# A change to a kernel

A Trainium2 kernel in Tile for eight cores. Each change is traced through the code before it is run; then its result is given, and at the end why.

## The inputs

From the reference program:

~~~python
D_MODEL = 1024
BATCH = 1
SEQ = 512
DEPTH = 2
CHUNK = 64
N_META = 16
SSM_GROUP = 16
SSM_GROUPS = D_MODEL // SSM_GROUP
SSM_STATE = 64
SSM_DT_MIN = 1e-3
SSM_DT_MAX = 1e-1
N_HEADS = 16
N_KV_HEADS = 4
HEAD_DIM = 64
Q_PER_KV = N_HEADS // N_KV_HEADS
WINDOW = 128
WINDOW_CHUNKS = WINDOW // CHUNK
QKV_DIM = (N_HEADS + 2 * N_KV_HEADS) * HEAD_DIM
D_FF = -(-8 * D_MODEL // (3 * 256)) * 256
RMS_EPS = 1e-5
NEG_INF = -1e30
kernel_name = "interleaved_s5_swa_sink_hybrid"
_drawn_inputs = setup_float32
def setup_float32(seed: int = 0) -> dict:
    key = jax.random.key(0)
    ks = jax.random.split(key, 24)
    n_ssm = (DEPTH + 1) // 2
    n_att = DEPTH // 2
    f32 = jnp.float32
    nrm = lambda k, shape, s: jax.random.normal(k, shape, f32) * s
    n_idx = jnp.arange(SSM_STATE, dtype=f32)
    return {
        "x": nrm(ks[0], (BATCH, SEQ, D_MODEL), 1.0),
        "meta_tokens": nrm(ks[1], (N_META, D_MODEL), 1.0),
        "ln_mix": 1.0 + nrm(ks[2], (DEPTH, D_MODEL), 0.02),
        "ln_ffn": 1.0 + nrm(ks[3], (DEPTH, D_MODEL), 0.02),
        "ssm_lam_re": -0.5 + nrm(ks[4], (n_ssm, SSM_GROUPS, SSM_STATE), 0.01),
        "ssm_lam_im": math.pi * n_idx[None, None, :] + nrm(ks[5], (n_ssm, SSM_GROUPS, SSM_STATE), 0.01),
        "ssm_log_dt": jax.random.uniform(ks[6], (n_ssm, SSM_GROUPS), f32,
                                         minval=math.log(SSM_DT_MIN), maxval=math.log(SSM_DT_MAX)),
        "ssm_b_re": nrm(ks[7], (n_ssm, SSM_GROUPS, SSM_STATE, SSM_GROUP), (2 * SSM_GROUP) ** -0.5),
        "ssm_b_im": nrm(ks[8], (n_ssm, SSM_GROUPS, SSM_STATE, SSM_GROUP), (2 * SSM_GROUP) ** -0.5),
        "ssm_c_re": nrm(ks[9], (n_ssm, SSM_GROUPS, SSM_GROUP, SSM_STATE), SSM_STATE ** -0.5),
        "ssm_c_im": nrm(ks[10], (n_ssm, SSM_GROUPS, SSM_GROUP, SSM_STATE), SSM_STATE ** -0.5),
        "ssm_d": nrm(ks[11], (n_ssm, D_MODEL), 1.0),
        "ssm_w_glu_a": nrm(ks[12], (n_ssm, D_MODEL, D_MODEL), D_MODEL ** -0.5),
        "ssm_w_glu_b": nrm(ks[13], (n_ssm, D_MODEL, D_MODEL), D_MODEL ** -0.5),
        "attn_w_qkv": nrm(ks[14], (n_att, D_MODEL, QKV_DIM), D_MODEL ** -0.5),
        "attn_b_qkv": nrm(ks[15], (n_att, QKV_DIM), 0.02),
        "attn_sinks": nrm(ks[16], (n_att, N_HEADS), 0.5),
        "attn_w_o": nrm(ks[17], (n_att, N_HEADS * HEAD_DIM, D_MODEL), (N_HEADS * HEAD_DIM) ** -0.5),
        "attn_b_o": nrm(ks[18], (n_att, D_MODEL), 0.02),
        "ffn_w_gate": nrm(ks[19], (DEPTH, D_MODEL, D_FF), D_MODEL ** -0.5),
        "ffn_w_up": nrm(ks[20], (DEPTH, D_MODEL, D_FF), D_MODEL ** -0.5),
        "ffn_w_down": nrm(ks[21], (DEPTH, D_FF, D_MODEL), D_FF ** -0.5),
        "ln_f": 1.0 + nrm(ks[22], (D_MODEL,), 0.02),
    }
def setup_float32(seed=0):
    import zlib
    import numpy as np
    out = dict(_drawn_inputs(seed))
    spreads = {}
    factors = {'ln_mix': 5.061,
     'ln_ffn': 2.93,
     'ssm_lam_re': 64.0,
     'attn_b_qkv': 2.863,
     'attn_sinks': 64.0,
     'attn_b_o': 19.821,
     'ln_f': 7.964}
    for name, (base, spread) in spreads.items():
        noise = np.random.default_rng([zlib.crc32(name.encode()), seed]).standard_normal(out[name].shape)
        drawn = base * np.exp(spread * noise) if base else spread * noise
        out[name] = __import__('jax').numpy.asarray(drawn.astype(out[name].dtype))
    for name, factor in factors.items():
        out[name] = (out[name] * factor).astype(out[name].dtype)
    return out
def setup_inputs():
    return {k: jnp.asarray(v).astype(jnp.bfloat16) for k, v in setup_float32(0).items()}
~~~

## The kernel

This version passes the check below. Parts that the changes do not touch are left out, as marked.

~~~python
import math
import concourse.bass as bass
from concourse import mybir
ALL = ("core_a", "core_b", "hbm")
G8 = [list(range(8))]
BF = mybir.dt.bfloat16
F32 = mybir.dt.float32
HF = mybir.dt.float16
AF = mybir.ActivationFunctionType
OP = mybir.AluOpType
AX = mybir.AxisListType
D = 1024
T = 8
NCH = 66
HALF = ((0, 34), (34, 32))
TOK = ((0, 272), (272, 256))
FT = ((0, 128), (128, 128), (256, 96))
EPS = 1e-5
MAGIC = 12582912.0
def input_shard_spec():
    return {
        "x": (None, None, ALL),
        "meta_tokens": (None, ALL),
        "ln_mix": (None, ALL),
        "ln_ffn": (None, ALL),
        "ssm_lam_re": (None, ALL, None),
        "ssm_lam_im": (None, ALL, None),
        "ssm_log_dt": (None, ALL),
        "ssm_b_re": (None, ALL, None, None),
        "ssm_b_im": (None, ALL, None, None),
        "ssm_c_re": (None, ALL, None, None),
        "ssm_c_im": (None, ALL, None, None),
        "ssm_d": (None, ALL),
        "ssm_w_glu_a": (None, None, ALL),
        "ssm_w_glu_b": (None, None, ALL),
        "attn_sinks": (None, ALL),
        "attn_w_o": (None, None, ALL),
        "attn_b_o": (None, ALL),
# ... lines 39 to 45 stand in the diff
    shape = list(ap.shape)
    shape[axis] = n
    return ap.to_broadcast(shape)
def kernel(tc, ins, outs):
    nc = tc.nc
    from contextlib import ExitStack
    with ExitStack() as st:
        sb = st.enter_context(tc.sbuf_pool(name="sb", bufs=1))
        wk = st.enter_context(tc.sbuf_pool(name="wk", bufs=2))
        ps = st.enter_context(tc.psum_pool(name="ps", bufs=8))
        build(tc, nc, ins, outs[0], sb, wk, ps)
def build(tc, nc, ins, out, sb, wk, psp):
    pe, ve, ac, po, sy = nc.tensor, nc.vector, nc.scalar, nc.gpsimd, nc.sync
    def S(shape, dt, name):
        return sb.tile(shape, dt, name=name)
    def W(shape, dt, tag, bufs=None):
        return wk.tile(shape, dt, name=tag, tag=tag, **({"bufs": bufs} if bufs else {}))
    def X(shape, dt, name, tag):
        return sb.tile(shape, dt, name=name, tag=tag)
    def P(shape, dt, name):
        return psp.tile(shape, dt, name=name, tag="ps")
    def tt(eng, o, a, b, op):
        return eng.tensor_tensor(out=o, in0=a, in1=b, op=op)
    def ts(eng, o, a, s1, s2, op0, op1=OP.bypass):
        return eng.tensor_scalar(out=o, in0=a, scalar1=s1, scalar2=s2, op0=op0, op1=op1)
    def stt(o, a, s, b, op0, op1):
        return ve.scalar_tensor_tensor(out=o, in0=a, scalar=s, in1=b, op0=op0, op1=op1)
    def act(o, i, f, **k):
        return ac.activation(out=o, in_=i, func=f, **k)
    def mm(o, l, r, start, stop):
        return pe.matmul(o, l, r, start=start, stop=stop)
    xs = S([NCH, T, 128], BF, "xs")
    lam = S([8, 2, 2, 64], BF, "lam")
    ldt = S([128, 8], BF, "ldt")
    braw = S([128, 2, 8, 16], BF, "braw")
    craw = S([128, 2, 2, 64], BF, "craw")
    rows = S([128, 2, 128], BF, "rows")
    cols = S([128, 8], BF, "cols")
    sy.dma_start(out=xs[2:NCH], in_=ins["x"][0].rearrange("(c t) d -> c t d", t=T))
    ac.dma_start(out=xs[0:2], in_=ins["meta_tokens"].rearrange("(c t) d -> c t d", t=T))
    for i, nm in enumerate(("ssm_lam_re", "ssm_lam_im")):
        eng = (sy, ac)[i]
        eng.dma_start(out=lam[:, i], in_=bc(ins[nm][0], 1, 2))
    po.dma_start(out=ldt[:], in_=ins["ssm_log_dt"][0].partition_broadcast(128))
    for i, nm in enumerate(("ssm_b_re", "ssm_b_im")):
        src = ins[nm][0].rearrange("g n p -> n g p")
        (sy, ac)[i].dma_start(out=braw[64 * i:64 * i + 64, 0], in_=src)
        (ac, sy)[i].dma_start(out=braw[64 - 64 * i:128 - 64 * i, 1], in_=src)
    for i, nm in enumerate(("ssm_c_re", "ssm_c_im")):
        src = ins[nm][0].rearrange("g p n -> (g p) n")
        po.dma_start(out=craw[:, 0, i], in_=src)
        po.dma_start(out=craw[:, 1, 1 - i], in_=src)
    po.dma_start(out=rows[:, 0], in_=ins["ln_mix"][0].partition_broadcast(128))
    po.dma_start(out=rows[:, 1], in_=ins["ssm_d"][0].partition_broadcast(128))
    wglu = S([128, 2, 8, 128], BF, "wglu")
# ... lines 101 to 110 stand in the diff
        sy.dma_start(out=wdn[l][:, 0:2], in_=ins["ffn_w_down"][l, 0:256].rearrange("(k p) f -> p k f", p=128))
        sy.dma_start(out=wdn[l][0:96, 2], in_=ins["ffn_w_down"][l, 256:352])
    for i, nm in enumerate(("ssm_w_glu_a", "ssm_w_glu_b")):
        sy.dma_start(out=wglu[:, i], in_=ins[nm][0].rearrange("(k p) f -> p k f", p=128))
    col = lambda ap: ap.unsqueeze(1)
    sy.dma_start(out=cols[:, 0:1], in_=col(ins["ln_ffn"][0]))
    sy.dma_start(out=cols[:, 1:2], in_=col(ins["ln_mix"][1]))
    sy.dma_start(out=cols[:, 2:3], in_=col(ins["ln_ffn"][1]))
    load_ffn(0)
    pid = sy.partition_id()
    wqkv = ins["attn_w_qkv"][0].rearrange("(k p) f -> p k f", p=128)
# ... lines 122 to 140 stand in the diff
                     fill=0.0, base=0, channel_multiplier=1)
    ident = wide[:, 0:128]
    id16 = S([128, 128], HF, "id16")
    po.tensor_copy(id16[:], ident)
    blk = S([128, 128], BF, "blk")
    po.memset(blk[:], 1.0 / D)
    po.affine_select(out=blk[:], in_=blk[:], pattern=[[-16, 8], [0, 16]], compare_op=OP.is_ge,
                     fill=0.0, base=0, channel_multiplier=1)
    po.affine_select(out=blk[:], in_=blk[:], pattern=[[16, 8], [0, 16]], compare_op=OP.is_ge,
                     fill=0.0, base=15, channel_multiplier=-1)
    NK = 82
    kt = S([128, NK], F32, "kt")
    po.iota(kt[:, 0:8], pattern=[[-1, 8]], base=7, channel_multiplier=0, allow_small_or_imprecise_dtypes=True)
    po.iota(kt[:, 8:16], pattern=[[1, 8]], base=1, channel_multiplier=0, allow_small_or_imprecise_dtypes=True)
    po.iota(kt[:, 16:82], pattern=[[8, 66]], base=-8, channel_multiplier=0, allow_small_or_imprecise_dtypes=True)
    onec = S([128, 1], BF, "onec")
    po.memset(onec[:], 1.0 / D)
    one8 = S([8, 128], BF, "one8")
    po.memset(one8[:], 1.0)
    sgn = S([128, 1], F32, "sgn")
    po.memset(sgn[0:64], -1.0)
    po.memset(sgn[64:128], 1.0)
    nsgn = S([128, 1], F32, "nsgn")
    po.memset(nsgn[0:64], 1.0)
    po.memset(nsgn[64:128], -1.0)
    halfpi = S([128, 1], F32, "halfpi")
    po.memset(halfpi[:], math.pi / 2)
    epst = S([128, 1], F32, "epst")
    po.memset(epst[:], EPS)
    colf = S([128, 8], F32, "colf")
    xT = P([128, 8, NCH], BF, "xT")
    xg = S([NCH, 8, T, 16], BF, "xg")
    xv = xs[:].rearrange("c t (g p) -> c g t p", g=8)
    ve.tensor_copy(xg[:, 0:5], xv[:, 0:5])
    ac.copy(xg[:, 5:8], xv[:, 5:8])
    for g in range(8):
        pe.transpose(xT[:, g], xg[:, g].rearrange("c t p -> c (t p)"), wide[0:NCH, 0:NCH])
    sq = S([128, 8, NCH], BF, "sq")
    act(sq[:], xT[:], AF.Square)
    pss = P([128, NCH], F32, "pss")
    for g in range(8):
        mm(pss[:], blk[:], sq[:, g], g == 0, g == 7)
    ss0 = S([128, NCH], F32, "ss0")
    ac.copy(ss0[:], pss[:])
    ss0g = S([128, 8, NCH], F32, "ss0g")
    with tc.collective(replica_groups=G8, shared_outs=[ss0g[:]], sems=1, stream="A") as cc:
        inc = cc.remote_dma_broadcast_einops(ss0g[:], ss0[:], remote_sem=cc.sems[0], repeat="R p f -> S p R f")
        cc.wait_inc(cc.sems[0], inc, acquire=[ss0g[:]])
    h0 = S([128, NCH, T], BF, "h0")
    hT = P([128, T, NCH], BF, "hT")
    for t in range(T):
        pe.transpose(hT[:, t], xs[:, t], wide[0:NCH, 0:NCH])
    ac.copy(h0[:], hT[:].rearrange("p t c -> p c t"))
    plam = P([128, 2, 8], BF, "plam")
    for i in range(2):
        pe.transpose(plam[:, i], lam[:, i], wide[0:8, 0:8])
    lre = S([128, 8], F32, "lre")
    ts(ve, lre[:], plam[:, 0], -1e-4, None, OP.min)
    lim = S([128, 8], F32, "lim")
    ve.tensor_copy(lim[:], plam[:, 1])
    dtt = S([128, 8], F32, "dtt")
    act(dtt[:], ldt[:], AF.Exp)
    f1 = S([128, 8], F32, "f1")
    stt(f1[:], lim[:], 1.0 / (2 * math.pi), dtt[:], OP.mult, OP.mult)
    a1 = S([128, 8], F32, "a1")
    tt(ve, a1[:], lre[:], dtt[:], OP.mult)
    ph = S([128, 8, NK], F32, "ph")
    tt(ve, ph[:], bc(f1[:], 2, NK), bc(kt[:], 1, 8), OP.mult)
    am = S([128, 8, 16], F32, "am")
    tt(ve, am[:], bc(a1[:], 2, 16), bc(kt[:, 0:16], 1, 8), OP.mult)
    mag = S([128, 8, 16], F32, "mag")
    act(mag[:], am[:], AF.Exp)
    rr = S([128, 8, NK], F32, "rr")
    ts(ve, rr[:], ph[:], MAGIC, -MAGIC, OP.add, OP.add)
    tt(ve, ph[:], ph[:], rr[:], OP.subtract)
    stt(rr[:], ph[:], -1.0, ph[:], OP.mult, OP.max)
    sn = S([128, 8, NK], F32, "sn")
    act(sn[:], ph[:], AF.Sin, scale=6.283185)
    cs = S([128, 8, NK], F32, "cs")
    act(cs[:], rr[:], AF.Sin, scale=-6.283185, bias=halfpi[:])
# ... lines 221 to 229 left out
    tt(po, den[:], den[:], t0[:], OP.add)
    ve.reciprocal(den[:], den[:])
# ... lines 232 to 236 left out
    ts(ve, nre[:], Lre[:, :, 8], -1.0, None, OP.add)
# ... lines 238 to 242 left out
    tt(ve, cre[:], cre[:], t1[:], OP.add)
    t2 = S([128, 8], F32, "t2")
    tt(ve, cim[:], nim, qre[:], OP.mult)
    tt(ve, t2[:], nre[:], qim[:], OP.mult)
    tt(ve, cim[:], cim[:], t2[:], OP.subtract)
    gain = rows[:, 0].rearrange("p (g c) -> p g c", g=8)
    BA = S([128, 8, 16], F32, "BA")
    BB = S([128, 8, 16], F32, "BB")
    tt(po, BA[:], braw[:, 0], gain, OP.mult)
    tt(po, BB[:], braw[:, 1], gain, OP.mult)
    ts(po, BB[:], BB[:], sgn[:], None, OP.mult)
    cA = S([128, 8, 16], F32, "cA")
    cB = S([128, 8, 16], F32, "cB")
    u1 = S([128, 8, 16], F32, "u1")
    u2 = S([128, 8, 16], F32, "u2")
    tt(ve, cA[:], BA[:], bc(cre[:], 2, 16), OP.mult)
    tt(ve, u1[:], BB[:], bc(cim[:], 2, 16), OP.mult)
    tt(ve, cA[:], cA[:], u1[:], OP.add)
    tt(ve, cB[:], BB[:], bc(cre[:], 2, 16), OP.mult)
    tt(ve, u2[:], BA[:], bc(cim[:], 2, 16), OP.mult)
    tt(ve, cB[:], cB[:], u2[:], OP.subtract)
    W1 = S([128, 8, T, 16], HF, "W1")
    W2 = S([128, 8, T, 16], HF, "W2")
    tt(ve, W1[:], bc(cA[:], 2, T), bc(Lre[:, :, 0:8], 3, 16), OP.mult)
    tt(ve, W2[:], bc(cB[:], 2, T), bc(Lim[:, :, 0:8], 3, 16), OP.mult)
    pc = P([128, 2, 128], BF, "pc")
    for i in range(2):
        pe.transpose(pc[:, i], craw[:, i], ident)
    CA = S([128, 8, 16], F32, "CA")
    CB = S([128, 8, 16], F32, "CB")
    C16 = S([128, 8, 16], HF, "C16")
    ts(ve, CA[:], pc[:, 0].rearrange("p (g c) -> p g c", g=8), nsgn[:], None, OP.mult)
    ts(ve, CB[:], pc[:, 1].rearrange("p (g c) -> p g c", g=8), -1.0, None, OP.mult)
    po.tensor_copy(C16[:], CA[:])
    Wst = S([128, 8, 128], HF, "Wst")
    Wsw = S([128, 8, 128], HF, "Wsw")
    for hf in range(2):
        pw = P([128, 4, 128], F32, "pw")
        for i in range(4):
            g = hf * 4 + i
            mm(pw[:, i], W1[:, g].rearrange("n t p -> n (t p)"), ident, True, False)
            mm(pw[:, i], W2[:, g].rearrange("n t p -> n (t p)"), ident, False, True)
        gs = slice(hf * 4, hf * 4 + 4)
        ac.copy(Wst[:, gs], pw[:])
        ac.copy(Wsw[:, gs, 0:64], pw[:, :, 64:128])
        ac.mul(out=Wsw[:, gs, 64:128], in_=pw[:, :, 0:64], mul=-1.0)
    pg = P([128, 8, 16], F32, "pgk")
    for g in range(8):
        mm(pg[:, g], W1[:, g].rearrange("n t p -> n (t p)"), C16[:, g], True, False)
        mm(pg[:, g], W2[:, g].rearrange("n t p -> n (t p)"), C16[:, g], False, True)
    K16 = S([128, 8, 16], HF, "K16")
    ac.copy(K16[:], pg[:])
    dg = S([128, 128], F32, "dg")
    tt(po, dg[:], rows[:, 0], rows[:, 1], OP.mult)
    dgr = W([128, 8, T, 16], F32, "vv", 2)
    tt(po, dgr[:], bc(dg[:].rearrange("p (g c) -> p g c", g=8), 2, T),
       bc(ident.rearrange("p (t c) -> p t c", t=T), 1, 8), OP.mult)
    M = S([128, 8, T, 16], HF, "M")
    for hf in range(2):
        pm = P([128, 4, 8, 16], F32, "pm")
        for i in range(4):
            t = hf * 4 + i
            mm(pm[:, i], wide[:, 16 * (7 - t):16 * (7 - t) + 128], K16[:], True, True)
        tsl = slice(hf * 4, hf * 4 + 4)
        tt(ve, M[:, :, tsl], pm[:].rearrange("p t g c -> p g t c"), dgr[:, :, tsl], OP.add)
    E1 = S([128, 8, T, 16], HF, "E1")
    E2 = S([128, 8, T, 16], HF, "E2")
    LreE, LimE = bc(Lre[:, :, 8:16], 3, 16), bc(Lim[:, :, 8:16], 3, 16)
    v1 = W([128, 8, T, 16], F32, "vv", 2)
    v2 = W([128, 8, T, 16], F32, "vv", 2)
    v3 = W([128, 8, T, 16], F32, "vv", 2)
    v4 = W([128, 8, T, 16], F32, "vv", 2)
    tt(ve, v1[:], bc(CA[:], 2, T), LreE, OP.mult)
    tt(po, v2[:], bc(CB[:], 2, T), LimE, OP.mult)
    tt(ve, E1[:], v1[:], v2[:], OP.add)
    tt(po, v3[:], bc(CB[:], 2, T), LreE, OP.mult)
    tt(ve, v4[:], bc(CA[:], 2, T), LimE, OP.mult)
    tt(ve, E2[:], v3[:], v4[:], OP.subtract)
    rate = S([128, 8, 35], F32, "rate")
    po.memset(rate[:], 0.0)
    po.tensor_copy(rate[:, :, 1:35], mag[:, :, 15:16].to_broadcast([128, 8, 34]))
    rateB = S([128, 8, 32], F32, "rateB")
    po.tensor_copy(rateB[:], rate[:, :, 0:32])
    ve.tensor_copy(colf[:], cols[:])
    rs0 = S([128, NCH], F32, "rs0")
    ve.tensor_reduce(out=rs0[:], in_=ss0g[:].rearrange("p r c -> p c r"), axis=AX.X, op=OP.add)
    act(rs0[:], rs0[:], AF.Ln, bias=epst[:])
    act(rs0[:], rs0[:], AF.Exp, scale=-0.5)
    u = S([128, 8, NCH], HF, "u")
    tt(ve, u[:], xT[:], bc(rs0[:], 1, 8), OP.mult)
    carry = None
    gsend = []
    for h in range(2):
        c0, n = HALF[h]
        wd = 35 if h == 0 else 32
        p1 = P([128, 8, wd - 1], F32, "p1")
        p2 = P([128, 8, wd - 1], F32, "p2")
        for g in range(8):
            rhs = u[:, g, c0:c0 + wd - 1]
            mm(p1[:, g], Wst[:, g], rhs, True, True)
            mm(p2[:, g], Wsw[:, g], rhs, True, True)
        cst = cs[:, :, 16 + c0:16 + c0 + wd]
        snt = sn[:, :, 16 + c0:16 + c0 + wd]
        b = S([128, 8, wd], F32, f"b{h}")
        b2 = W([128, 8, wd - 1], F32, "b2")
        s = S([128, 8, wd], F32, f"s{h}")
        tt(ve, b[:, :, 1:wd], p1[:], cst[:, :, 1:wd], OP.mult)
        tt(ve, b2[:], p2[:], snt[:, :, 1:wd], OP.mult)
        tt(ve, b[:, :, 1:wd], b[:, :, 1:wd], b2[:], OP.add)
        if h == 0:
            po.memset(b[:, :, 0:1], 0.0)
        else:
            ve.tensor_copy(b[:, :, 0:1], carry)
        r = rate if h == 0 else rateB
        ve.tensor_tensor_scan(out=s[:].rearrange("p g c -> p (g c)"), data0=r[:].rearrange("p g c -> p (g c)"),
                              data1=b[:].rearrange("p g c -> p (g c)"), initial=0.0, op0=OP.mult, op1=OP.add)
        carry = s[:, :, 34:35] if h == 0 else None
        q1 = S([128, 8, n], HF, f"q1{h}")
        q2 = S([128, 8, n], HF, f"q2{h}")
        tt(ve, q1[:], s[:, :, 0:n], cst[:, :, 0:n], OP.mult)
        tt(ve, q2[:], s[:, :, 0:n], snt[:, :, 0:n], OP.mult)
        gl = S([n, T, 8, 16], HF, f"gl{h}")
        for k in range(2):
            py = P([n, 4, T, 16], F32, "py")
            for i in range(4):
                g = k * 4 + i
                mm(py[:, i], u[:, g, c0:c0 + n], M[:, g], True, False)
                mm(py[:, i], q1[:, g], E1[:, g], False, False)
                mm(py[:, i], q2[:, g], E2[:, g], False, True)
            act(gl[:, :, k * 4:k * 4 + 4].rearrange("p t g c -> p g t c"), py[:], AF.Gelu_apprx_tanh)
        pt = P([128, T, n], HF, "pt")
        for t in range(T):
            pe.transpose(pt[:, t], gl[:, t], id16[0:n, 0:n])
        gs_ = S([128, n, T], HF, f"gs{h}")
# ... lines 377 to 645 stand in the diff
~~~

## The check

Each version is built for the chip and then run in the instruction-level simulator with its race detector on. The run must end, and the outputs must be finite and agree with the reference within bounds. A version can fail by a data race, a semaphore race, a deadlock, NaN or inf, wrong values, a read of memory that it has not written, or a refusal by the build. The simulator fills memory that was never written with NaN and refuses most reads of bytes that still belong to an earlier tile. Tile gives a tile its slot at its first write; tiles of one tag take their slots in the order in which the code first writes them, while other ready work may be reordered; a deadlock over slots is found when the kernel is built.

## Change 1, to the kernel above

~~~diff
--- before.py
+++ after.py
@@ -39,7 +39,6 @@
         "ffn_w_gate": (None, None, ALL),
         "ffn_w_up": (None, None, ALL),
         "ffn_w_down": (None, ALL, None),
-        "ln_f": (ALL,),
     }
 def bc(ap, axis, n):
     ap = ap.unsqueeze(axis)
@@ -101,10 +100,9 @@
     wgu = [S([128, 2, 8, 352], BF, f"wgu{l}") for l in range(2)]
     wdn = [S([128, 3, D], BF, f"wdn{l}") for l in range(2)]
     wq = S([128, 8, 128], BF, "wq")
-    wk2 = S([128, 8, 2, 64], BF, "wk2")
-    wv2 = S([128, 8, 2, 64], BF, "wv2")
+    wkv = S([128, 8, 2, 64], BF, "wkv")
     wo = S([128, 8, 128], BF, "wo")
-    lnf = S([128, 128], BF, "lnf")
+    lnf = S([32, D], BF, "lnf")
     def load_ffn(l):
         for i, nm in enumerate(("ffn_w_gate", "ffn_w_up")):
             sy.dma_start(out=wgu[l][:, i], in_=ins[nm][l].rearrange("(k p) f -> p k f", p=128))
@@ -122,19 +120,17 @@
     sy.dma_start(out=wq[:], in_=wqkv[:, :, bass.ds(pid * 128, 128)])
     kvo = (pid // 2) * 64
     for j in range(2):
-        sy.dma_start(out=wk2[:, :, j], in_=wqkv[:, :, bass.ds(kvo + 1024, 64)])
-        sy.dma_start(out=wv2[:, :, j], in_=wqkv[:, :, bass.ds(kvo + 1280, 64)])
+        sy.dma_start(out=wkv[:, :, j], in_=wqkv[:, :, bass.ds(kvo + 1024 + 256 * j, 64)])
     bqkv = ins["attn_b_qkv"][0].unsqueeze(1)
     sy.dma_start(out=cols[:, 3:4], in_=bqkv[bass.ds(pid * 128, 128)])
     for j in range(2):
         h = slice(64 * j, 64 * j + 64)
-        sy.dma_start(out=cols[h, 4:5], in_=bqkv[bass.ds(kvo + 1024, 64)])
-        sy.dma_start(out=cols[h, 5:6], in_=bqkv[bass.ds(kvo + 1280, 64)])
+        sy.dma_start(out=cols[h, 4:5], in_=bqkv[bass.ds(kvo + 1024 + 256 * j, 64)])
         sy.dma_start(out=cols[h, 7:8], in_=ins["attn_sinks"][0:1, j:j + 1].to_broadcast([64, 1]))
     sy.dma_start(out=cols[:, 6:7], in_=col(ins["attn_b_o"][0]))
     sy.dma_start(out=wo[:], in_=ins["attn_w_o"][0].rearrange("(k p) f -> p k f", p=128))
     load_ffn(1)
-    sy.dma_start(out=lnf[:], in_=ins["ln_f"][:].partition_broadcast(128))
+    sy.dma_start(out=lnf[:], in_=ins["ln_f"][:].partition_broadcast(32))
     wide = S([128, 240], BF, "wide")
     po.memset(wide[:], 1.0)
     po.affine_select(out=wide[:], in_=wide[:], pattern=[[-1, 240]], compare_op=OP.is_equal,
@@ -377,269 +373,327 @@
         ve.tensor_copy(gs_[:], pt[:].rearrange("p t c -> p c t"))
         gsend.append(gs_)
     streams = ("A", "B")
-    def allgather(h, pairs):
-        outs_ = [o for o, _, _ in pairs]
-        with tc.collective(replica_groups=G8, shared_outs=outs_, sems=len(pairs), stream=streams[h]) as cc:
-            for (o, i, pat), sem in zip(pairs, cc.sems):
-                inc = cc.remote_dma_broadcast_einops(o, i, remote_sem=sem, repeat=pat)
+    AGP = "R p f -> S p R f"
+    def exchange(m, triples, how="repeat"):
+        with tc.collective(replica_groups=G8, shared_outs=[o for o, _, _ in triples], sems=len(triples),
+                           stream=streams[m]) as cc:
+            for (o, i, pat), sem in zip(triples, cc.sems):
+                inc = cc.remote_dma_broadcast_einops(o, i, remote_sem=sem, **{how: pat})
                 cc.wait_inc(sem, inc, acquire=[o])
-    def alltoall(h, o, i):
-        with tc.collective(replica_groups=G8, shared_outs=[o], sems=1, stream=streams[h]) as cc:
-            inc = cc.remote_dma_broadcast_einops(o, i, remote_sem=cc.sems[0], rearrange="R p S f -> S p R f")
-            cc.wait_inc(cc.sems[0], inc, acquire=[o])
-    AGP = "R p f -> S p R f"
-    def send_normed(h, hres, n, lncol, key):
-        hs = S([128, n], HF, f"hs{key}{h}")
-        ts(ve, hs[:], hres, colf[:, lncol:lncol + 1], None, OP.mult)
-        s2 = S([128, n], BF, f"s2{key}{h}")
-        act(s2[:], hres, AF.Square)
+    NT = [n for _, n in TOK]
+    M0 = [n - 256 for n in NT]
+    g_, h1, h2, h3, hg, sg, R_, part, rcv, qb, pend = ([None, None] for _ in range(11))
+    kT = S([128, 528], HF, "kT")
+    vT = S([128, 528], HF, "vT")
+    vm = S([16, 64], HF, "vm")
+    sink = colf[:, 7:8]
+    for m in range(2):
+        qb[m] = S([128, 4, 128], HF, f"qb{m}")
+        po.memset(qb[m][:], 0.0)
+    selp = S([128, 48], HF, "selp")
+    po.memset(selp[:], 0.0)
+    self32 = S([128, 16], F32, "self32")
+    ve.tensor_reduce(out=self32[:], in_=ident.rearrange("k (r p) -> k p r", r=8), axis=AX.X, op=OP.add)
+    ve.tensor_copy(selp[:, 16:32], self32[:])
+    vpid = ve.partition_id()
+    def send_g(m):
+        g_[m] = X([128, 8, NT[m]], HF, f"gg{m}", f"X0{m}")
+        exchange(m, [(g_[m][:], gsend[m][:].rearrange("p c t -> p (c t)"), AGP)])
+    def glu_mm(m):
+        pa = P([128, NT[m]], F32, "pa")
+        pb = P([128, NT[m]], F32, "pb")
+        for k in range(8):
+            mm(pb[:], wglu[:, 1, k], g_[m][:, k], k == 0, k == 7)
+        for k in range(8):
+            mm(pa[:], wglu[:, 0, k], g_[m][:, k], k == 0, k == 7)
+        pend[m] = (pa, pb)
+    def glu_ep(m):
+        n = NT[m]
+        pa, pb = pend[m]
+        th = W([128, n], F32, "th")
+        tq = W([128, n], F32, "gt")
+        act(th[:], pb[:], AF.Exp, scale=-1.0)
+        ts(ve, th[:], th[:], 1.0, None, OP.add)
+        ve.reciprocal(th[:], th[:])
+        tt(ve, tq[:], pa[:], th[:], OP.mult)
+        h1[m] = S([128, n], F32, f"h1{m}")
+        tt(ve, h1[m][:], tq[:], h0[:, HALF[m][0]:HALF[m][0] + HALF[m][1]].rearrange("p c t -> p (c t)"), OP.add)
+    def send_h(m, res, lncol, key):
+        n = res[m].shape[1]
+        hs = S([128, n], HF, f"hs{key}{m}")
+        ts(ve, hs[:], res[m][:], colf[:, lncol:lncol + 1], None, OP.mult)
+        s2 = S([128, n], BF, f"s2{key}{m}")
+        act(s2[:], res[m][:], AF.Square)
         pr = P([1, n], F32, "pr")
         mm(pr[:], onec[:], s2[:], True, True)
-        ss = S([1, n], BF, f"ss{key}{h}")
+        ss = S([1, n], BF, f"ss{key}{m}")
         ac.copy(ss[:], pr[:])
-        hg = X([128, 8, n], HF, f"hg{key}{h}", f"X1{h}")
-        sg = S([8, n], BF, f"sg{key}{h}")
-        allgather(h, [(hg[:], hs[:], AGP), (sg[:], ss[:], "R p f -> S (R p) f")])
-        return hg, sg
-    def rstd(sg, n, key):
+        hg[m] = X([128, 8, n], HF, f"hg{key}{m}", f"X{dict(a=1, b=3, c=1)[key]}{m}")
+        sg[m] = S([8, n], BF, f"sg{key}{m}")
+        exchange(m, [(hg[m][:], hs[:], AGP), (sg[m][:], ss[:], "R p f -> S (R p) f")])
+    def rstd(m, n):
         pr = P([128, n], F32, "prs")
-        mm(pr[:], one8[:], sg[:], True, True)
+        mm(pr[:], one8[:], sg[m][:], True, True)
         R = W([128, n], F32, "R", 4)
         act(R[:], pr[:], AF.Ln, bias=epst[:])
         act(R[:], R[:], AF.Exp, scale=-0.5)
-        return R
-    def ffn_up(h, l, hg, R, n):
-        a = S([128, 3, n], HF, f"act{l}{h}")
+        R_[m] = R
+    def up(m, l, mids=()):
+        n = hg[m].shape[2]
+        a = X([128, 3, n], HF, f"act{l}{m}", f"act{m}")
         for f, (f0, fn) in enumerate(FT):
             pg_ = P([fn, n], F32, "pgate")
             pu_ = P([fn, n], F32, "pup")
             for k in range(8):
-                mm(pg_[:], wgu[l][:, 0, k, f0:f0 + fn], hg[:, k], k == 0, k == 7)
+                mm(pg_[:], wgu[l][:, 0, k, f0:f0 + fn], hg[m][:, k], k == 0, k == 7)
+            if f == 0:
+                rstd(m, n)
+            gt = W([fn, n], F32, "gt")
+            th = W([fn, n], F32, "th")
+            tt(ve, gt[:], pg_[:], R_[m][0:fn], OP.mult)
+            act(th[:], gt[:], AF.Exp, scale=-1.0)
             for k in range(8):
-                mm(pu_[:], wgu[l][:, 1, k, f0:f0 + fn], hg[:, k], k == 0, k == 7)
-            gt = W([fn, n], F32, "gt")
-            ut = W([fn, n], F32, "ut")
-            th = W([fn, n], F32, "th")
-            t_ = W([fn, n], F32, "tq")
-            tt(ve, gt[:], pg_[:], R[0:fn], OP.mult)
-            act(th[:], gt[:], AF.Exp, scale=-1.0)
-            tt(ve, ut[:], pu_[:], R[0:fn], OP.mult)
+                mm(pu_[:], wgu[l][:, 1, k, f0:f0 + fn], hg[m][:, k], k == 0, k == 7)
             ts(ve, th[:], th[:], 1.0, None, OP.add)
             ve.reciprocal(th[:], th[:])
-            tt(ve, t_[:], gt[:], th[:], OP.mult)
-            tt(ve, a[0:fn, f], t_[:], ut[:], OP.mult)
-        return a
-    h1 = []
-    g1 = []
-    for h in range(2):
-        t0_, n = TOK[h]
-        c0, nch = HALF[h]
-        gg = X([128, 8, n], HF, f"gg{h}", f"X0{h}")
-        allgather(h, [(gg[:], gsend[h][:].rearrange("p c t -> p (c t)"), AGP)])
-        pa = P([128, n], F32, "pa")
-        pb = P([128, n], F32, "pb")
-        for k in range(8):
-            mm(pb[:], wglu[:, 1, k], gg[:, k], k == 0, k == 7)
-        for k in range(8):
-            mm(pa[:], wglu[:, 0, k], gg[:, k], k == 0, k == 7)
-        th = W([128, n], F32, "th")
-        act(th[:], pb[:], AF.Exp, scale=-1.0)
-        tq = W([128, n], F32, "gt")
-        ts(ve, th[:], th[:], 1.0, None, OP.add)
-        ve.reciprocal(th[:], th[:])
-        tt(ve, tq[:], pa[:], th[:], OP.mult)
-        hh = S([128, n], F32, f"h1{h}")
-        tt(ve, hh[:], tq[:], h0[:, c0:c0 + nch].rearrange("p c t -> p (c t)"), OP.add)
-        h1.append(hh)
-        g1.append(send_normed(h, hh[:], n, 0, "a"))
-    h2 = []
-    g2 = []
-    for h in range(2):
-        _, n = TOK[h]
-        hg, sg = g1[h]
-        R = rstd(sg, n, f"Ra{h}")
-        a = ffn_up(h, 0, hg, R, n)
-        part = X([128, 8, n], HF, f"part{h}", f"X2{h}")
+            tt(ve, gt[:], gt[:], th[:], OP.mult)
+            tt(ve, a[0:fn, f], gt[:], pu_[:], OP.mult)
+            for i, fun in mids:
+                if i == f:
+                    fun()
+        pend[m] = a
+    def down0(m, mids=()):
+        n = NT[m]
+        a = pend[m]
+        part[m] = X([128, 8, n], HF, f"part{m}", f"X2{m}")
         for r in range(8):
             pd = P([128, n], F32, "pd")
             for f, (f0, fn) in enumerate(FT):
                 mm(pd[:], wdn[0][0:fn, f, r * 128:r * 128 + 128], a[0:fn, f], f == 0, f == 2)
             if r % 2:
-                ac.copy(part[:, r], pd[:])
+                ve.tensor_copy(part[m][:, r], pd[:])
             else:
-                ve.tensor_copy(part[:, r], pd[:])
-        rcv = X([128, 8, n], HF, f"rcv{h}", f"X0{h}")
-        alltoall(h, rcv[:], part[:])
-        r4 = W([128, 4, n], F32, "r4")
-        r2 = W([128, 2, n], F32, "r2")
-        tt(ve, r4[:], rcv[:, 0:4], rcv[:, 4:8], OP.add)
+                ac.copy(part[m][:, r], pd[:])
+            for i, fun in mids:
+                if i == r:
+                    fun()
+        rcv[m] = X([128, 8, n], HF, f"rcv{m}", f"X4{m}")
+        exchange(m, [(rcv[m][:], part[m][:], "R p S f -> S p R f")], "rearrange")
+    def reduce0(m):
+        n = NT[m]
+        r4 = W([128, 4, n], HF, "vv", 2)
+        r2 = W([128, 2, n], F32, "vv", 2)
+        tt(ve, r4[:], rcv[m][:, 0:4], rcv[m][:, 4:8], OP.add)
         tt(ve, r2[:], r4[:, 0:2], r4[:, 2:4], OP.add)
-        hh = S([128, n], F32, f"h2{h}")
         tt(ve, r2[:, 0], r2[:, 0], r2[:, 1], OP.add)
-        tt(ve, hh[:], r2[:, 0], h1[h][:], OP.add)
-        h2.append(hh)
-        g2.append(send_normed(h, hh[:], n, 1, "b"))
-    kT = S([128, 528], HF, "kT")
-    vT = S([128, 528], HF, "vT")
-    vm = S([16, 128], HF, "vm")
-    h3 = []
-    g3 = []
-    h3b = []
-    qb = []
-    for h in range(2):
-        q = S([128, 4, 128], HF, f"qb{h}")
-        po.memset(q[:], 0.0)
-        qb.append(q)
-    sink = colf[:, 7:8]
-    for h in range(2):
-        t0_, n = TOK[h]
-        m0 = n - 256
-        hg, sg = g2[h]
-        R = rstd(sg, n, f"Rb{h}")
+        tt(ve, r2[:, 0], r2[:, 0], R_[m][:], OP.mult)
+        h2[m] = S([128, n], F32, f"h2{m}")
+        tt(ve, h2[m][:], r2[:, 0], h1[m][:], OP.add)
+    def qkv(m):
+        t0_, n = TOK[m]
+        m0 = M0[m]
         pk = P([128, n], F32, "pk")
         for k in range(8):
-            mm(pk[:], wk2[:, k].rearrange("p a b -> p (a b)"), hg[:, k], k == 0, k == 7)
+            mm(pk[:], wkv[:, k].rearrange("p a b -> p (a b)"), hg[m][:, k], k == 0, k == 7)
+        rstd(m, n)
+        kv = W([128, n], F32, "gt")
+        tt(ve, kv[:], pk[:], R_[m][:], OP.mult)
+        sl = slice(t0_, t0_ + n)
+        ts(ve, vT[64:128, sl], kv[64:128], colf[64:128, 4:5], None, OP.add)
+        act(kT[0:64, sl], kv[0:64], AF.Identity, bias=colf[0:64, 4:5])
+        act(kT[64:128, sl], kv[0:64], AF.Identity, bias=colf[0:64, 4:5])
         pq = P([128, 256], F32, "pq")
         for k in range(8):
-            mm(pq[:], wq[:, k], hg[:, k, m0:n], k == 0, k == 7)
-        pv = P([128, n], F32, "pv")
-        for k in range(8):
-            mm(pv[:], wv2[:, k].rearrange("p a b -> p (a b)"), hg[:, k], k == 0, k == 7)
-        kq = W([128, n], F32, "gt")
-        tt(ve, kq[:], pk[:], R[:], OP.mult)
-        act(kT[:, t0_:t0_ + n], kq[:], AF.Identity, bias=colf[:, 4:5])
+            mm(pq[:], wq[:, k], hg[m][:, k, m0:n], k == 0, k == 7)
         qq = W([128, 256], F32, "gt")
-        tt(ve, qq[:], pq[:], R[:, m0:n], OP.mult)
+        tt(ve, qq[:], pq[:], R_[m][:, m0:n], OP.mult)
         for j in range(2):
             hs_ = slice(64 * j, 64 * j + 64)
-            act(qb[h][hs_, :, hs_], qq[hs_].rearrange("p (c q) -> p c q", c=4), AF.Identity, bias=colf[hs_, 3:4])
-        vq = W([128, n], F32, "gt")
-        tt(ve, vq[:], pv[:], R[:], OP.mult)
-        ts(ve, vT[:, t0_:t0_ + n], vq[:], colf[:, 5:6], None, OP.add)
-        vw = S([128, 4, 128], HF, f"vw{h}")
-        pvw = P([128, 4, 128], HF, "pvw")
+            o_, i_ = qb[m][hs_, :, hs_], qq[hs_].rearrange("p (c q) -> p c q", c=4)
+            if j:
+                act(o_, i_, AF.Identity, bias=colf[hs_, 3:4])
+            else:
+                ts(ve, o_, i_, colf[hs_, 3:4], None, OP.add)
+    def attn(m, mids=()):
+        mids = dict(mids)
+        vw = S([128, 4, 64], HF, f"vw{m}")
+        pvw = P([128, 5, 64], HF, "pvw")
+        idv = id16[64:128, 64:128]
         for i in range(4):
-            c = 4 * h + i
+            c = 4 * m + i
             if c == 0:
-                pe.transpose(pvw[0:64, 0], vT[:, 16:80], id16[:])
+                pe.transpose(pvw[0:64, 0], vT[64:128, 16:80], idv)
             else:
-                pe.transpose(pvw[:, i], vT[:, 16 + 64 * (c - 1):16 + 64 * (c + 1)], id16[:])
-        if h == 0:
-            ve.tensor_copy(vw[0:64, 0], pvw[0:64, 0])
-            ve.tensor_copy(vw[:, 1:4], pvw[:, 1:4])
-            pvm = P([16, 128], HF, "pvm")
-            pe.transpose(pvm[:], vT[:, 0:16], id16[:])
-            ve.tensor_copy(vm[:], pvm[:])
-        else:
-            ve.tensor_copy(vw[:], pvw[:])
-        po_ = P([128, 4, 128], F32, "pout")
+                pe.transpose(pvw[:, i], vT[64:128, 16 + 64 * (c - 1):16 + 64 * (c + 1)], idv)
+        if m == 0:
+            pe.transpose(pvw[0:16, 4], vT[64:128, 0:16], idv)
+        sc = []
         for pr_ in range(2):
-            sc = P([128, 2, 144], F32, "sc")
+            s_ = P([128, 2, 144], F32, "sc")
+            for i in range(2):
+                c = 4 * m + 2 * pr_ + i
+                lq = qb[m][:, 2 * pr_ + i]
+                if c < 2:
+                    w_ = 80 if c == 0 else 144
+                    mm(s_[:, i, 0:w_], lq, kT[:, 0:w_], True, True)
+                else:
+                    mm(s_[:, i, 0:16], lq, kT[:, 0:16], True, True)
+                    mm(s_[:, i, 16:144], lq, kT[:, 16 + 64 * (c - 1):16 + 64 * (c + 1)], True, True)
+            sc.append(s_)
+        if 0 in mids:
+            mids[0]()
+        nk = [[80 if 4 * m + 2 * p + i == 0 else 144 for i in range(2)] for p in range(2)]
+        prb, lsum = [], []
+        for pr_ in range(2):
+            s_ = sc[pr_]
             mx = W([128, 2], F32, "mx")
-            for i in range(2):
-                c = 4 * h + 2 * pr_ + i
-                lo = 16 if c == 0 else 16 + 64 * (c - 1)
-                nk = 64 if c == 0 else 128
-                lq = qb[h][:, 2 * pr_ + i]
-                mm(sc[:, i, 0:16], lq, kT[:, 0:16], True, True)
-                mm(sc[:, i, 16:16 + nk], lq, kT[:, lo:lo + nk], True, True)
-            if h == 0 and pr_ == 0:
-                ve.tensor_reduce(out=mx[:, 0:1], in_=sc[:, 0, 0:80], axis=AX.X, op=OP.max)
-                ve.tensor_reduce(out=mx[:, 1:2], in_=sc[:, 1], axis=AX.X, op=OP.max)
+            if nk[pr_][0] < 144:
+                ve.tensor_reduce(out=mx[:, 0:1], in_=s_[:, 0, 0:80], axis=AX.X, op=OP.max)
+                ve.tensor_reduce(out=mx[:, 1:2], in_=s_[:, 1], axis=AX.X, op=OP.max)
             else:
-                ve.tensor_reduce(out=mx[:], in_=sc[:], axis=AX.X, op=OP.max)
+                ve.tensor_reduce(out=mx[:], in_=s_[:], axis=AX.X, op=OP.max)
             nm = W([128, 2], F32, "nm")
             ts(ve, mx[:], mx[:], 0.125, sink, OP.mult, OP.max)
             ts(ve, nm[:], mx[:], -1.0, None, OP.mult)
-            prb = W([128, 2, 144], HF, "prb")
+            p_ = W([128, 2, 144], HF, "prb")
             l_ = W([128, 2], F32, "lsum")
             es = W([128, 2], F32, "es")
-            ptw = P([128, 2, 128], HF, "ptw")
-            ptm = P([16, 2, 128], HF, "ptm")
             for i in range(2):
-                c = 4 * h + 2 * pr_ + i
-                nk = 80 if c == 0 else 144
-                act(prb[:, i, 0:nk], sc[:, i, 0:nk], AF.Exp, scale=0.125, bias=nm[:, i:i + 1], accum_out=l_[:, i:i + 1])
+                w_ = nk[pr_][i]
+                act(p_[:, i, 0:w_], s_[:, i, 0:w_], AF.Exp, scale=0.125, bias=nm[:, i:i + 1], accum_out=l_[:, i:i + 1])
             act(es[:], nm[:], AF.Exp, bias=sink)
+            prb.append(p_)
+            lsum.append((l_, es))
+        if m == 0:
+            ve.tensor_copy(vw[0:64, 0], pvw[0:64, 0])
+            ve.tensor_copy(vw[:, 1:4], pvw[:, 1:4])
+            ve.tensor_copy(vm[:], pvw[0:16, 4])
+        else:
+            ve.tensor_copy(vw[:], pvw[:, 0:4])
+        if 1 in mids:
+            mids[1]()
+        pts = []
+        for pr_ in range(2):
+            l_, es = lsum[pr_]
+            p_ = prb[pr_]
             tt(ve, l_[:], l_[:], es[:], OP.add)
             ve.reciprocal(l_[:], l_[:])
+            ptw = P([128, 4, 128], HF, "ptw")
+            for i in range(2):
+                w_ = nk[pr_][i]
+                ts(ve, p_[:, i, 0:w_], p_[:, i, 0:w_], l_[:, i:i + 1], None, OP.mult)
+                pe.transpose(ptw[0:w_ - 16, i], p_[:, i, 16:w_], id16[:])
+                pe.transpose(ptw[0:16, 2 + i], p_[:, i, 0:16], id16[:])
+            pts.append(ptw)
+        po_ = P([64, 4, 128], F32, "pout")
+        for pr_ in range(2):
+            ptw = pts[pr_]
             pT = W([128, 2, 128], HF, "pT")
             pTm = W([16, 2, 128], HF, "pTm")
+            if nk[pr_][0] < 144:
+                ac.copy(pT[0:64, 0], ptw[0:64, 0])
+                ac.copy(pT[:, 1], ptw[:, 1])
+            else:
+                ac.copy(pT[:], ptw[:, 0:2])
+            ve.tensor_copy(pTm[:], ptw[0:16, 2:4])
             for i in range(2):
-                c = 4 * h + 2 * pr_ + i
-                nk = 64 if c == 0 else 128
-                ts(ve, prb[:, i, 0:16 + nk], prb[:, i, 0:16 + nk], l_[:, i:i + 1], None, OP.mult)
-                pe.transpose(ptw[0:nk, i], prb[:, i, 16:16 + nk], id16[:])
-                pe.transpose(ptm[:, i], prb[:, i, 0:16], id16[:])
-            if h == 0 and pr_ == 0:
-                ve.tensor_copy(pT[0:64, 0], ptw[0:64, 0])
-                ve.tensor_copy(pT[:, 1], ptw[:, 1])
-            else:
-                ve.tensor_copy(pT[:], ptw[:])
-            ac.copy(pTm[:], ptm[:])
-            for i in range(2):
-                c = 4 * h + 2 * pr_ + i
-                nk = 64 if c == 0 else 128
+                w_ = nk[pr_][i] - 16
                 o_ = po_[:, 2 * pr_ + i]
-                mm(o_, vw[0:nk, 2 * pr_ + i], pT[0:nk, i], True, False)
+                mm(o_, vw[0:w_, 2 * pr_ + i], pT[0:w_, i], True, False)
                 mm(o_, vm[:], pTm[:, i], False, True)
-        oT = S([128, 4, 64], HF, f"oT{h}")
-        ve.tensor_copy(oT[0:64], po_[0:64, :, 0:64])
-        ac.copy(oT[64:128], po_[64:128, :, 64:128])
-        og = X([128, 8, 256], HF, f"og{h}", f"X0{h}")
-        allgather(h, [(og[:], oT[:].rearrange("p c q -> p (c q)"), AGP)])
+        oT = S([128, 4, 64], HF, f"oT{m}")
+        ve.tensor_copy(oT[0:64], po_[:, :, 0:64])
+        ac.copy(oT[64:128], po_[:, :, 64:128])
+        og = X([128, 8, 256], HF, f"og{m}", f"X0{m}")
+        g_[m] = og
+        exchange(m, [(og[:], oT[:].rearrange("p c q -> p (c q)"), AGP)])
+    def wo_(m):
         pw_ = P([128, 256], F32, "pwo")
         for k in range(8):
-            mm(pw_[:], wo[:, k], og[:, k], k == 0, k == 7)
-        hh = S([128, 256], F32, f"h3{h}")
-        stt(hh[:], pw_[:], colf[:, 6:7], h2[h][:, m0:n], OP.add, OP.add)
-        h3.append(hh)
-        g3.append(send_normed(h, hh[:], 256, 2, "c"))
-        hb = S([128, 256], HF, f"h3b{h}")
-        hl = S([128, 256], HF, f"h3l{h}")
-        ac.copy(hb[:], hh[:])
-        tt(ve, hl[:], hh[:], hb[:], OP.subtract)
-        h3b.append((hb, hl))
-    for h in range(2):
-        hg, sg = g3[h]
-        R = rstd(sg, 256, f"Rc{h}")
-        a = ffn_up(h, 1, hg, R, 256)
-        part = X([128, 8, 2, 128], HF, f"fpart{h}", f"X2{h}")
+            mm(pw_[:], wo[:, k], g_[m][:, k], k == 0, k == 7)
+        h3[m] = S([128, 256], F32, f"h3{m}")
+        stt(h3[m][:], pw_[:], colf[:, 6:7], h2[m][:, M0[m]:NT[m]], OP.add, OP.add)
+    rtok, resT = [None, None], [None, None]
+    def resid(m):
+        hb = S([128, 256], HF, f"h3b{m}")
+        ac.copy(hb[:], h3[m][:])
+        pt = P([128, 2, 128], HF, "prt")
+        for tl in range(2):
+            pe.transpose(pt[:, tl], hb[:, tl * 128:tl * 128 + 128], id16[:])
+        resT[m] = S([128, 2, 128], HF, f"resT{m}")
+        ve.tensor_copy(resT[m][:], pt[:])
+        pr = P([128, 2], F32, "prk")
+        for tl in range(2):
+            mm(pr[:, tl:tl + 1], sg[m][:, tl * 128:tl * 128 + 128], one8[:, 0:1], True, True)
+        rt = S([128, 2], F32, f"rtok{m}")
+        act(rt[:], pr[:], AF.Ln, bias=epst[:])
+        act(rt[:], rt[:], AF.Exp, scale=-0.5)
+        rtok[m] = rt
+    def down1(m, mids=()):
+        a = pend[m]
+        rt = rtok[m]
+        part[m] = X([128, 2, 8, 128], HF, f"fpart{m}", f"X2{m}")
         for tl in range(2):
             for ch in range(2):
                 pd = P([128, 4, 128], F32, "pdn")
                 for f, (f0, fn) in enumerate(FT):
                     mm(pd[:], a[0:fn, f, tl * 128:tl * 128 + 128], wdn[1][0:fn, f, ch * 512:ch * 512 + 512], f == 0, f == 2)
-                o_ = part[:, ch * 4:ch * 4 + 4, tl]
+                o_ = part[m][:, tl, ch * 4:ch * 4 + 4]
                 if ch:
-                    ac.copy(o_, pd[:])
+                    ts(ve, o_, pd[:], rt[:, tl:tl + 1], None, OP.mult)
                 else:
-                    ve.tensor_copy(o_, pd[:])
-        rcv = X([128, 8, 2, 128], HF, f"frcv{h}", f"X0{h}")
-        alltoall(h, rcv[:].rearrange("p r a b -> p r (a b)"), part[:].rearrange("p r a b -> p r (a b)"))
-        p4 = P([128, 2, 128], F32, "p4")
-        for r in range(8):
-            mm(p4[:], ident, rcv[:, r], r == 0, False)
+                    act(o_, pd[:], AF.Copy, scale=rt[:, tl:tl + 1])
+            mine = part[m][:, tl, bass.ds(vpid, 1)].rearrange("p a b -> p (a b)")
+            tt(ve, mine, mine, resT[m][:, tl], OP.add)
+        rcv[m] = X([128, 2, 1024], HF, f"frcv{m}", f"X4{m}")
+        exchange(m, [(rcv[m][:].rearrange("p a b -> p (a b)"), part[m][:].rearrange("p a r b -> p (a r b)"),
+                      "R (S p) f -> S (R p) f")], "rearrange")
+    def final(m):
+        pf = [P([32, 512], F32, "pf") for _ in range(2)]
+        fs = S([32, 4], F32, f"fs{m}")
+        ob = S([32, 2, 512], BF, f"ob{m}")
+        for ch in range(2):
+            for tl in range(2):
+                mm(pf[ch][:], selp[:, 16 - 16 * tl:48 - 16 * tl], rcv[m][:, tl, ch * 512:ch * 512 + 512], tl == 0, tl == 1)
+            junk = W([32, 512], BF, "junk")
+            act(junk[:], pf[ch][:], AF.Square, accum_out=fs[:, ch:ch + 1])
+        tt(ve, fs[:, 2:3], fs[:, 0:1], fs[:, 1:2], OP.add)
+        act(fs[:, 3:4], fs[:, 2:3], AF.Ln, scale=1.0 / D, bias=epst[0:32])
+        act(fs[:, 3:4], fs[:, 3:4], AF.Exp, scale=-0.5)
+        for ch in range(2):
+            stt(ob[:, ch], pf[ch][:], fs[:, 3:4], lnf[:, ch * 512:ch * 512 + 512], OP.mult, OP.mult)
+        fo = X([128, 2, 1024], BF, f"fo{m}", f"X0{m}")
+        exchange(m, [(fo[:, tl], ob[16 * tl:16 * tl + 16].rearrange("p a b -> p (a b)"), "R p f -> S (R p) f")
+                     for tl in range(2)])
         for tl in range(2):
-            for j in range(2):
-                mm(p4[:, tl], h3b[h][j][:, tl * 128:tl * 128 + 128], ident, False, tl == 1 and j == 1)
-        h4 = S([128, 2, 128], F32, f"h4{h}")
-        ve.tensor_copy(h4[:], p4[:])
-        fs = S([128, 2], F32, f"fs{h}")
-        junk = S([128, 2, 128], BF, f"junk{h}")
-        for tl in range(2):
-            act(junk[:, tl], p4[:, tl], AF.Square, accum_out=fs[:, tl:tl + 1])
-        fg = S([128, 8, 2], F32, f"fg{h}")
-        allgather(h, [(fg[:], fs[:], AGP)])
-        fr = S([128, 2], F32, f"fr{h}")
-        ve.tensor_reduce(out=fr[:], in_=fg[:].rearrange("p r t -> p t r"), axis=AX.X, op=OP.add)
-        act(fr[:], fr[:], AF.Ln, scale=1.0 / D, bias=epst[:])
-        act(fr[:], fr[:], AF.Exp, scale=-0.5)
-        ob = S([128, 2, 128], BF, f"ob{h}")
-        for tl in range(2):
-            stt(ob[:, tl], h4[:, tl], fr[:, tl:tl + 1], lnf[:], OP.mult, OP.mult)
-        fo = X([128, 8, 2, 128], BF, f"fo{h}", f"X1{h}")
-        allgather(h, [(fo[:].rearrange("p r a b -> p r (a b)"), ob[:].rearrange("p a b -> p (a b)"), AGP)])
-        for tl in range(2):
-            t0_ = 256 * h + 128 * tl
-            sy.dma_start(out=out[0, t0_:t0_ + 128].rearrange("t (r f) -> t r f", r=8), in_=fo[:, :, tl])
+            t0_ = 256 * m + 128 * tl
+            eng = (sy, ac)[tl]
+            eng.dma_start(out=out[0, t0_:t0_ + 128], in_=fo[:, tl])
+    ET = mybir.EngineType
+    with tc.manual_schedule(engines={ET.PE, ET.Activation, ET.DVE}):
+        for m in range(2):
+            send_g(m)
+        glu_mm(0)
+        glu_ep(0)
+        glu_mm(1)
+        send_h(0, h1, 0, "a")
+        glu_ep(1)
+        send_h(1, h1, 0, "a")
+        up(0, 0)
+        down0(0)
+        up(1, 0, [(2, lambda: (reduce0(0), send_h(0, h2, 1, "b")))])
+        down0(1)
+        qkv(0)
+        attn(0, [(1, lambda: (reduce0(1), send_h(1, h2, 1, "b")))])
+        qkv(1)
+        wo_(0)
+        send_h(0, h3, 2, "c")
+        attn(1)
+        up(0, 1, [(1, lambda: (wo_(1), send_h(1, h3, 2, "c")))])
+        resid(0)
+        down1(0)
+        up(1, 1)
+        resid(1)
+        down1(1)
+        final(0)
+        final(1)
~~~

### Trace

1. The diff, hunk by hunk.
   - `ln_f` loses its shard entry, so each core has the full row. `lnf` becomes `[32, D]`, broadcast to 32 partitions.
   - `wk2` and `wv2` merge into `wkv`, with j=0 holding K and j=1 holding V.
   - The bias loads change: `cols[h, 4:5]` takes K then V, and the load into `cols[h, 5:6]` goes.
   - `allgather`/`alltoall` become `exchange`. `vT`, `vm`, `vw`, `selp` and `self32` are new or reshaped.
   - The FFN defers the up-branch rstd to `reduce0` or `rtok`. Tags `X3m`, `X4m`, `actm` and `vv` are used.
   - The attention V path uses partitions 64..127. Layer 1 moves its reduction to `final`, 16 tokens per core and token tile.
   - The body runs under `manual_schedule` for PE, ACT and DVE.

2. `lnf` is read as `lnf[:, ch*512:ch*512+512]` against `pf[ch]` of 32 partitions. The broadcast DMA writes all 1024 columns on all 32. The operands match, and only `pf` lies in PSUM.

3. `wkv`: j=0 starts at column kvo+1024 and j=1 at kvo+1280, 64 columns each. With pid=7, kvo=192, giving 1216..1279 and 1472..1535, the last inside the 1536 columns. Query heads 14 and 15 use KV head 3, which agrees.

4. `cols` has eight columns; who writes each? 0, 1 and 2 come from the three `ln` loads. Column 3 comes from `bqkv[bass.ds(pid * 128, 128)]`. Column 4 comes from the j loop on rows 0..63 and 64..127. Column 6 is `attn_b_o` and column 7 is `attn_sinks`. The old writer of column 5, `sy.dma_start(out=cols[h, 5:6], ...)`, is deleted and nothing printed replaces it.

5. Is column 5 still read? Every new use of `colf` names 0, 1, 2, 3, 4, 6 or 7, so no arithmetic consumes it. But the unchanged line `ve.tensor_copy(colf[:], cols[:])` reads the whole `[128, 8]` tile. It covers bytes 10..11 of each partition's 16-byte row, on all 128 partitions. `S([128, 8], BF, "cols")` initialises nothing, and no printed memset touches `cols`. The omitted ranges 221 to 229, 232 to 236 and 238 to 242 sit among the SSM coefficient computations; no printed line shows a writer there. So this copy reads 128 elements that were never written, on every schedule and before the attention biases are used. The passing code copies `vw[0:64, 0]` apart from `vw[:, 1:4]` though rows 64..127 of slot 0 are unused, which avoids such a read.

6. V transposes: `vT[64:128, 16:80]` with `id16[64:128, 64:128]` have equal start partitions and K=64. Output `pvw[0:64, 0]` is 64 by 64, and the others are 128 by 64. `pvw` takes 5*64*2 = 640 bytes, inside one bank. The lower half of `vT` is never written and never read. For m=0, `vw[0:64, 0]` is copied alone and matmul uses `w_`=64 rows. The V path closes.

7. K duplication: `act(kT[64:128, sl], kv[0:64], ..., bias=colf[0:64, 4:5])` has input and bias on one partition range and output on another, starting at quadrant 2. Rows 64..127 of `colf` column 4 hold the V bias, and the vector write to `vT[64:128]` uses them. `oT[64:128]` likewise receives head 1 from PSUM rows 0..63.

8. Deferred scale: `up` forms silu(gate*R)*up_raw. The down product is linear, so `reduce0` multiplies by `R_[m]` before adding `h1`. Is `R_[0]` replaced early? `reduce0(0)` runs at f=2 of `up(1, 0)`, before `qkv(0)` calls `rstd(0, n)`. `reduce0(1)` runs inside `attn(0)`, before `qkv(1)`. The R tiles come as up0, up1, qkv0, qkv1, up0', up1'; with four slots the fifth reuses the first, whose last reader is `reduce0(0)`. The values hold.

9. Layer 1: `rtok` comes from `sg` times a ones column, giving 128 tokens by 1 for each tl. The residual is transposed and added at block `vpid` of `part`, so each channel slice is added once. `"R (S p) f -> S (R p) f"` splits 128 tokens into 8 by 16. For tl=0, `selp[:, 16:48]` puts the sum over R in rows 0..15. For tl=1, `selp[:, 0:32]` puts it in rows 16..31. Each `pf` takes 2048 bytes, one bank. The gather restores 128 tokens per tl.

10. PSUM slots: tag `ps` has eight. During `attn(0)` there are `pvw` and two `sc`, then `pr` in the middle call, then two `ptw` and `po_`: at most seven from this sequence. In `up` two tiles are live plus `prs` and later `pr`, in `up(0, 1)` after `pwo`. No later tile must be written before its slot's earlier reader in program order.

11. Tags: `X0` goes gg, og, fo; `X4` goes rcv, frcv; `X1` goes hga, hgc. Each predecessor's readers stand earlier in the code. `vv` slots hold 4096 bytes against 2176 for both `r4` and `r2`. SBUF gains from `X3` and `X4` are about 17 KiB, offset by the removed `r4`, `r2`, `ut`, `tq` and paired `act` tiles.

12. The other changed paths close on the printed lines. The one certain fault is the whole-tile copy of `cols` after its column-5 load went. It occurs on every schedule. The fill value there is NaN, so a NaN report is the nearest alternative; the cause is a read of never-written bytes. The forecast is a failure by that read.

Verdict before the run: it reads memory that it has not written, or goes out of bounds (chance of passing: 12 in 100).

### Result

The version read memory that it had not written, or went out of bounds.

~~~text
concourse.bass_interp.WorkerFailure: Worker process crashed during simulation: 1 (exit code 1), 2 (exit code 1), 3 (exit code 1), 4 (exit code 1), 5 (exit code 1), 6 (exit code 1), 7 (exit code 1), 8 (exit code 1)
Worker 1 raised RuntimeError: Attempt to read data for sbuf tensor cols_109 (id: 12) accessed memory that's partially uninitialized
(The other workers' errors are in this exception's `raised`, and on stderr.)
~~~

## Trying a fix

Step 5 found it. The message's partially uninitialized tensor `cols_109` is `cols`, whose column 5 lost its load; `ve.tensor_copy(colf[:], cols[:])` still takes all eight. The repair copies only columns 0 to 4 and 6 to 7, since nothing printed reads `colf` column 5.

~~~diff
--- before.py
+++ after.py
@@ -320,5 +320,6 @@
     rateB = S([128, 8, 32], F32, "rateB")
     po.tensor_copy(rateB[:], rate[:, :, 0:32])
-    ve.tensor_copy(colf[:], cols[:])
+    ve.tensor_copy(colf[:, 0:5], cols[:, 0:5])
+    ve.tensor_copy(colf[:, 6:8], cols[:, 6:8])
     rs0 = S([128, NCH], F32, "rs0")
     ve.tensor_reduce(out=rs0[:], in_=ss0g[:].rearrange("p r c -> p c r"), axis=AX.X, op=OP.add)
~~~

Both copies read only loaded columns, and every later printed use of `colf` names 0 to 4, 6 or 7. No tile or byte is added, only one Vector instruction. The V transposes, the masked attention widths and the final 32-row sum also close on paper. The remaining risk is a second fault behind the first: the run stopped before the rewritten exchanges, the manual order and the dynamic residual slice proved themselves. Chance of passing: 80 in 100.

The patched version passed the check.

The run confirms that with column 5 left out of the copy the version passes the check; the patched version was not run on a chip. The patch cures the fault, since nothing reads the unwritten bytes of `cols` any more. It adds no order between engines and gives up no part of the change. No other printed line reads `cols`, so there is no second place to mend.

## Why change 1 failed

The deciding rule comes from the stated check: a Vector copy that reads memory that the version has not written fails, whether or not any later arithmetic uses the value. In the kernel before the change, the two column-5 loads, one for each half of the partitions, kept the whole-tile copy legal. By the code, a chip would copy stale bytes into a column nothing consumes; no chip run was made.

The trace in hindsight. The forecast was right, and by the real cause. Step 4 found the deleted writer and step 5 followed it to the whole-tile copy, which decided the case.

Two side statements are false. Step 1 lists `vT` among buffers that "are new or reshaped"; it is `S([128, 528], HF, "vT")` before and after. Step 6 says "the others are 128 by 64"; for m=0 the fifth output, `pvw[0:16, 4]`, is 16 by 64. The 640-byte total stands.

Step 5 leaned partly on the left-out lines between 221 and 242, supposing no writer of column 5 there; the message, with the pass of the patched version, settles that. That pass also settles, for the check, the doubts on PSUM slots, tags, the R tiles and the token reduction.

To carry over. When a change packs data into fewer columns and drops a column's load, look for whole-tile reads of that tile that stayed unchanged, even if no later arithmetic uses the dropped column.
